# A change to a kernel

A Trainium2 kernel in raw Bass. Each change is traced through the code before it is run; then its result is given, and at the end why.

## The inputs

From the reference program:

~~~python
D_MODEL = 2048
BATCH = 1
SEQ = 256
DEPTH = 2
CHUNK = 64
N_META = 16
N_MIXERS = 2
N_S5_LAYERS = (DEPTH + 1) // 2
N_ATT_LAYERS = DEPTH // 2
EPS = 1e-6
S5_WIDTH = D_MODEL // 2
S5_GROUP = 16
S5_GROUPS = S5_WIDTH // S5_GROUP
S5_STATE = 64
DT_MIN = 1e-3
DT_MAX = 1e-1
HEAD_DIM = 64
N_HEADS = D_MODEL // HEAD_DIM
N_KV = N_HEADS // 8
GQA = N_HEADS // N_KV
Q_WIDTH = N_HEADS * HEAD_DIM
KV_WIDTH = N_KV * HEAD_DIM
WINDOW = 128
WINDOW_CHUNKS = WINDOW // CHUNK
REL_BUCKETS = 32
REL_MAX_DIST = 128
D_FF = 4 * D_MODEL
kernel_name = "hybrid_s5_swa_sink_streaming_trunk"
~~~

The reference program's inputs, by name, type and shape:

~~~text
x: float32 [1, 256, 2048]
meta_tokens: float32 [16, 2048]
norm_mix_gain: float32 [2, 2048]
norm_mlp_gain: float32 [2, 2048]
s5_w_in: float32 [1, 2048, 1024]
s5_log_dt: float32 [1, 64]
s5_a_re: float32 [1, 64, 64]
s5_a_im: float32 [1, 64, 64]
s5_b_re: float32 [1, 64, 64, 16]
s5_b_im: float32 [1, 64, 64, 16]
s5_c_re: float32 [1, 64, 16, 64]
s5_c_im: float32 [1, 64, 16, 64]
s5_d: float32 [1, 1024]
s5_w_glu: float32 [1, 1024, 1024]
s5_b_glu: float32 [1, 1024]
s5_w_out: float32 [1, 1024, 2048]
attn_w_qkv: float32 [1, 2048, 2560]
attn_q_gain: float32 [1, 64]
attn_k_gain: float32 [1, 64]
attn_sinks: float32 [1, 32]
attn_w_o: float32 [1, 2048, 2048]
rel_bias_table: float32 [32, 32]
mlp_w1: float32 [2, 2048, 8192]
mlp_w2: float32 [2, 8192, 2048]
~~~

## The kernel

This version passes the check below. Parts that the changes do not touch are left out, as marked.

~~~python
import math
from contextlib import ExitStack
import numpy as np
import concourse.bass as bass
from concourse import mybir
F32, F32R, I32 = mybir.dt.float32, mybir.dt.float32r, mybir.dt.int32
ACT, ALU, AX = mybir.ActivationFunctionType, mybir.AluOpType, mybir.AxisListType
D, NMETA, SEQ = 2048, 16, 256
L = NMETA + SEQ
KT = D // 128
EPS = 1e-6
WIDTH, GROUPS, GCH, STATE = D // 2, 64, 16, 64
CT = WIDTH // 128
PAIRS = GROUPS // 2
CHUNKS = L // 2
HD, NH, NKV = 64, 32, 4
CHUNK, NC = 64, SEQ // 64
HEADS = NH // NKV
KEYS = 2 * CHUNK + NMETA
MH = NMETA // 2
WIN = slice(MH, MH + 2 * CHUNK)
BLOCK = CHUNK + NMETA
RING = 4
# ... lines 24 to 35 left out
W2_ORDER = [(0, 0), (0, 1), (1, 0), (1, 1), (0, 2), (0, 3), (1, 2), (1, 3)] + [(g, j) for g in (2, 3) for j in range(4)]
W2_BANK = [4, 6, 0, 2]
ENDS = ({7: 0, 15: 1, 19: 2, 23: 3, 27: 4, 31: 5},
        {7: 0, 15: 1, **{16 + k: 2 + g for k, (g, j) in enumerate(W2_ORDER) if j == 3}})
# ... lines 40 to 44 left out
V_GAIN, V_D, V_BGLU, V_QG, V_KG, NVEC = 0, 64, 72, 80, 81, 82
# ... lines 46 to 67 left out
def trunk(nc, x, meta, g_mix, g_mlp, w_in, log_dt, a_re, a_im, b_re, b_im, c_re, c_im, d_skip,
# ... lines 69 to 72 left out
    def sem(name):
        if name not in sems:
            sems[name] = ctx.enter_context(nc.semaphore(name))
        return sems[name]
# ... lines 77 to 85 left out
    META_ENDS = [[KEYS, 4], [MH + 2 * CHUNK, 2], [1, MH]]
# ... lines 87 to 94 left out
    with ctx:
        h = sb("h", [128, KT, L])
        raw = sb("raw", [128, RING, 2, 512])
# ... lines 98 to 107 left out
        acc = ctx.enter_context(nc.psum_tensor("acc", [128, 8, 512], F32))
# ... lines 109 to 112 left out
        whi = at(WS, "whi", [128, RING, 2, 512], F32R)
        wlo = at(WS + 16384, "wlo", [128, RING, 2, 512], F32R)
        hg_hi = at(HG, "hg_hi", [128, KT, L], F32R)
        hg_lo = at(HG + 17408, "hg_lo", [128, KT, L], F32R)
        a_hi = at(A0, "a_hi", [128, CT, L], F32R)
        a_lo = at(A0 + 8704, "a_lo", [128, CT, L], F32R)
# ... lines 119 to 126 left out
        g_hi, g_lo = gt[:, :, 0, :], gt[:, :, 1, :]
# ... lines 128 to 138 left out
        tb = at(AR + 29440, "tb", [128, 2, CHUNKS])
# ... lines 140 to 166 left out
        qn = at(AR + 38912, "qn", [128, 4, SEQ])
        kk = at(AR + 43008, "kk", [128, NKV, (NC + 1) * BLOCK + NMETA])
        qmean = at(AR + 49664, "qmean", [128, SEQ])
# ... lines 170 to 175 left out
        qsq = at(AR + 63552, "qsq", [128, 4, SEQ])
        o_sb = at(AR + 67648, "o_sb", [128, KT, SEQ])
        vpad = at(AR + 67648, "vpad", [128, 2, NMETA + CHUNK + SEQ])
# ... lines 179 to 185 left out
        o_hi = at(HG, "o_hi", [128, KT, SEQ], F32R)
        o_lo = at(HG + 17408, "o_lo", [128, KT, SEQ], F32R)
        hg3 = at(AR + 17408, "hg3", [128, 2, KT, L], F32R)
        hg3_hi, hg3_lo = hg3[:, 0, :, :], hg3[:, 1, :, :]
        gained = [(hg_hi, hg_lo)] * 3 + [(hg3_hi, hg3_lo)]
        def y_of(i):
            return acc[:, 6 + i % 2, 0:L].rearrange("p (r c) -> p r c", r=2)
        out_rows = at(HG, "out_rows", [128, 2, D])
        bias_dram = nc.dram_tensor("bias_by_distance", (NH, NREL), F32, kind="Internal").ap()
        s_raw = [sem(f"raw_landed{k}") for k in range(RING)]
        block = ctx.enter_context(nc.Block())
        def half(h0, i):
            return h0 if i is None else h0 + 32 * i
        def load_half(sp, h0, i, src):
            if h0 >= RING:
                sp.wait_ge(sem("lo_split"), half(h0 - RING + 1, i))
            else:
                sp.wait_ge(sem("in_used"), N_IN - RING + h0 + 1)
            sp.dma_start(raw[:, h0 % RING, :, :], src).then_inc(s_raw[h0 % RING], 16)
        def split_hi(act, h0, i=None):
            k = h0 % RING
            n = 16 * ((N_IN + h0) // RING + 1)
            act.wait_ge(s_raw[k], n if i is None else n + 16 * (32 // RING) * i)
            if h0 >= RING:
                act.wait_ge(sem("half_used"), half(h0 - RING + 1, i))
            nc.scalar.activation(whi[:, k, :, :], raw[:, k, :, :], ACT.Copy).then_inc(sem("hi_split"), 1)
        def split_lo(dve, h0, i=None):
            k = h0 % RING
            dve.wait_ge(sem("hi_split"), half(h0 + 1, i))
            nc.vector.tensor_tensor(wlo[:, k, :, :], raw[:, k, :, :], whi[:, k, :, :],
                                    ALU.subtract).then_inc(sem("lo_split"), 1)
        def mm_half(pe, h0, i, bset, xh, xl, kt, cols, first, last, packed=False, midway=None):
            pe.wait_ge(sem("lo_split"), half(h0 + 1, i))
            k, n_tok = h0 % RING, cols.stop - cols.start
            for t in range(2):
                if t == 1 and midway:
                    midway()
                for j, (w, xx) in enumerate(((whi, xh), (whi, xl), (wlo, xh))):
                    for n in range(4):
                        o = acc[:, bset + n // 2, SEQ * (n % 2):SEQ * (n % 2 + 1)] if packed \
                            else acc[:, 4 * bset + n, 0:n_tok]
                        m = nc.tensor.matmul(o, w[:, k, t, 128 * n:128 * n + 128], xx[:, kt + t, cols],
                                             start=first and t == 0 and j == 0 and not (packed and n % 2),
                                             stop=last and t == 1 and j == 2, skip_group_check=packed)
            m.then_inc(sem("half_used"), 1)
        ALLT, REAL = slice(0, L), slice(NMETA, L)
        def mm_group(pe, h0, i, g0, gi, xh, xl, halves, cols, ready=None):
            if g0 >= 2:
                pe.wait_ge(sem("group_out"), g0 - 1 if gi is None else g0 - 1 + 6 * gi)
            for j in range(halves):
                if ready:
                    ready(j)
                mm_half(pe, h0 + j, i, g0 % 2, xh, xl, 2 * j, cols, j == 0, j == halves - 1)
        def norm_act(act, k, g, cols, written):
            act.wait_ge(*written)
            for t in range(4 * g, 4 * g + 4):
                last = nc.scalar.activation(gained[k][0][:, t, cols], h[:, t, cols], ACT.Copy,
                                            scale=vecs[:, V_GAIN + 16 * k + t:V_GAIN + 16 * k + t + 1])
            last.then_inc(sem("hg_hi_ready"), 1)
# ... lines 245 to 248 left out
        def norm_dve(dve, k, g, cols):
            dve.wait_ge(sem("hg_hi_ready"), 4 * (k - 1) + g + 1)
            for t in range(4 * g, 4 * g + 4):
                last = nc.vector.scalar_tensor_tensor(
# ... lines 253 to 255 left out
            last.then_inc(sem("hg_ready"), 1)
# ... lines 257 to 262 left out
        def norm_pe(pe, k, bank, cols):
            n = cols.stop - cols.start
            pe.wait_ge(sem("ssq_ready"), 4 * k)
            nc.tensor.matmul(acc[:, bank, 0:n], ones, sq6[:, SSQ[3][2], cols], start=True,
# ... lines 267 to 278 left out
            dve.wait_ge(sem("stat_ready"), k + 1)
            nc.vector.tensor_scalar(var[:, cols], acc[:, STAT_BANK[k], 0:n], 1.0 / D, EPS, ALU.mult,
                                    ALU.add).then_inc(sem("var_ready"), 1)
        def norm_root_dve(dve, k, cols):
            dve.wait_ge(sem("rs0_ready"), k)
            link(nc.vector.tensor_copy(rstd[:, cols], rs0[:, cols]))
            newton(rstd[:, cols], var[:, cols], rs0[:, cols])
        def norm_rstd_dve(dve, k, cols):
            norm_var_dve(dve, k, cols)
            norm_root_dve(dve, k, cols)
        def norm_rstd_act(act, k, cols):
            act.wait_ge(sem("var_ready"), k)
            nc.scalar.activation(rs0[:, cols], var[:, cols], ACT.Ln).then_inc(sem("ln_ready"), 1)
            act.wait_ge(sem("ln_ready"), k)
            nc.scalar.activation(rs0[:, cols], rs0[:, cols], ACT.Exp, scale=-0.5).then_inc(sem("rs0_ready"), 1)
        STAT_BANK = [4, 4 * ((G_MLP0 + 1) % 2), 4 * ((G_QKV + 1) % 2), 4 * ((G_MLP1 + 1) % 2)]
        def mlp_pe(pe, H, G, layer, c, cols):
            h0, g0 = H + 32 * c, G + 6 * c
            atok = slice(0, cols.stop - cols.start)
            k = 1 + 2 * layer
            for g in range(2):
                def ready(j):
                    if c == 0 and g == 0 and j % 2 == 0:
                        pe.wait_ge(sem("hg_ready"), 4 * (k - 1) + j // 2 + 1)
                    if c == 0 and g == 0 and j == 6:
                        pe.wait_ge(sem("group_out"), g0)
                        norm_pe(pe, k, STAT_BANK[k], cols)
                if c == 0 and g == 1:
                    pe.wait_ge(sem("var_ready"), k)
                mm_group(pe, h0 + 8 * g, None, g0 + g, None, *gained[k], 8, cols, ready)
            for g in range(4):
                def ready(j):
                    if g == 0 and j % 2 == 0:
                        pe.wait_ge(sem("a_ready"), 16 * layer + 2 * c + j // 2 + 1)
                mm_group(pe, h0 + 16 + 4 * g, None, g0 + 2 + g, None, a_hi, a_lo, 4, atok, ready)
# ... lines 314 to 326 stand in the diff
            for g in range(2):
                def ready(j):
                    if c == 0 and g == 0 and j % 2 == 0:
                        pe.wait_ge(sem("hg_ready"), 8 + j // 2 + 1)
                    if c == 0 and g == 0 and j == 6:
                        pe.wait_ge(sem("group_out"), g0)
                        norm_pe(pe, 3, STAT_BANK[3], REAL)
                if c == 0 and g == 1:
                    pe.wait_ge(sem("var_ready"), 3)
                pe.wait_ge(sem("group_out"), g0 + (2 * g - 2 if c else g - 1))
# ... lines 337 to 343 stand in the diff
                if j == 0 and c == 0:
                    for tb in range(2):
                        for t in range(4):
                            nc.tensor.matmul(acc[:, bank + tb, 128 * t:128 * t + 128],
                                             h[:, 4 * g + t, NMETA + 128 * tb:NMETA + 128 * tb + 128], ident,
                                             start=t == 0, stop=False, is_transpose=True, skip_group_check=True)
                if g == 0 and j % 2 == 0:
                    pe.wait_ge(sem("a_ready"), 16 + 2 * c + j // 2 + 1)
# ... lines 352 to 364 stand in the diff
            k = 1 + 2 * layer
            def a_count(m):
                return 16 * layer + 2 * c + m if i is None else 16 * layer + m + 2 * i
            def low(g):
                dve.wait_ge(sem("a_hi_ready"), a_count(g + 1))
                nc.vector.tensor_tensor(a_lo[:, 4 * g:4 * g + 4, 0:n], asq[:, :, 0:n],
                                        a_hi[:, 4 * g:4 * g + 4, 0:n], ALU.subtract).then_inc(sem("a_ready"), 1)
            for j in range(32):
                ends = ENDS[layer].get(j)
# ... lines 374 to 380 stand in the diff
                            dve.wait_ge(sem("a_sq_ready"), a_count(ends))
                        if layer:
                            dve.wait_ge(sem("low_part"), a_count(ends) - 15)
                            nc.vector.tensor_tensor(rbuf[:, :, 0:n], rbuf[:, :, 0:n], src,
                                                    ALU.add).then_inc(sem("both_parts"), 1)
                            dve.wait_ge(sem("both_parts"), a_count(ends) - 15)
                            src = rbuf[:, :, 0:n]
                        nc.vector.scalar_tensor_tensor(
                            out=rbuf[:, :, 0:n], in0=src, scalar=0.0,
                            in1=view(rstd[:, cols], [[0, 4], [1, n]]),
                            op0=ALU.max, op1=ALU.mult).then_inc(sem("group_out"), 1)
                    else:
                        g = ends - 2
                        dve.wait_ge(sem("group_out"), g0 + ends - 5 if i is None else g0 + ends - 5 + 6 * i)
                        if layer:
                            src = acc[:, W2_BANK[g]:W2_BANK[g] + 2, :]
# ... lines 397 to 403 stand in the diff
                if h0 + j + RING < H_END:
                    split_lo(dve, h0 + j + RING, i)
                if ends in (0, 1):
                    low(ends)
                if last_chunk and ends is not None and ends >= 2 and layer == 0:
                    norm_dve(dve, 2, ends - 2, ALLT)
        def bias_load(eng, k):
            bd = bias_dram
            if k < 2:
                eng.dma_start(bias_w[64 * k:64 * k + 64, :, :],
                              bass.AP(bd.tensor, REL0 - 2 * CHUNK + 1,
                                      [[1, 64], [NREL, NH], [1, 128]])).then_inc(sem("bias_landed"), 16)
            else:
                pr, par = (k - 2) // 2, k % 2
                first = REL0 - NMETA - CHUNK * (2 * pr + par + 1) + 1
                eng.dma_start(bias_m[64 * par:64 * par + 64, pr, :, :],
                              bass.AP(bd.tensor, first, [[1, 64], [NREL, NH], [1, NMETA]])).then_inc(sem("bias_landed"), 16)
        def mlp_act(act, H, G, layer, c, i, cols, last_chunk):
            h0, g0 = (H + 32 * c, G + 6 * c) if i is None else (H, G)
            n = cols.stop - cols.start
            for j in range(32):
                ends = ENDS[layer].get(j)
                if ends == 0 and i is None and c == 0:
                    norm_rstd_act(act, 1 + 2 * layer, cols)
                if h0 + j + RING < H_END:
                    split_hi(act, h0 + j + RING, i)
                if layer == 0 and c == 0 and i is None and j in BIAS_AFTER:
                    if j == BIAS_AFTER[0]:
                        act.wait_ge(sem("bias_stored"), 16)
                        act.wait_ge(sem("g_ready"), CT)
                    bias_load(act, BIAS_AFTER.index(j))
                if ends in (0, 1):
                    cnt = 16 * layer + ends + (2 * c if i is None else 2 * i)
                    if layer:
                        low = 4 * ((g0 + ends) % 2)
                        act.wait_ge(sem("half_used"), half(h0 + j + 1, i))
# ... lines 440 to 442 left out
                    act.wait_ge(sem("group_out"), g0 + ends + 1 if i is None else g0 + ends + 1 + 6 * i)
                    if layer or c or ends or i is not None:
# ... lines 445 to 447 left out
                    nc.scalar.activation(a_hi[:, 4 * ends:4 * ends + 4, 0:n], asq[:, :, 0:n],
                                         ACT.Copy).then_inc(sem("a_hi_ready"), 1)
                if last_chunk and ends is not None and ends >= 2 and layer == 0:
                    norm_act(act, 2, ends - 2, ALLT, (sem("group_out"), g0 + ends + 1))
# ... lines 452 to 454 left out
        ANGLE_PART = [slice(0, 8), slice(8, PAIRS)]
        def P(k):
            return prm[:, k, :]
        def raw_in(k, cols=256):
# ... lines 459 to 463 left out
        def _(sp):
            sp.dma_start(prow[:, 0, :], a_re[0].rearrange("(q g) p -> q (g p)", g=2)).then_inc(sem("par_landed"), 16)
            sp.dma_start(prow[:, 1, :], a_im[0].rearrange("(q g) p -> q (g p)", g=2)).then_inc(sem("par_landed"), 16)
            sp.dma_start(dtrow[:, :], log_dt[0].rearrange("(q g) -> q g", g=2)).then_inc(sem("par_landed"), 16)
            def x_block(b):
                for tb in range(2):
                    sp.dma_start(xs[:, tb, 512 * b:512 * b + 512],
                                 x[0, 128 * tb:128 * tb + 128, 512 * b:512 * b + 512]).then_inc(sem(f"x_landed{b}"), 16)
            def in_weights(k):
                if k < RING:
                    src, dst = w_in[0][512 * k:512 * k + 512, 0:256], raw_in(k)
                else:
                    sp.wait_ge(sem("in_used"), k - RING + 1)
                    src = w_in[0][1024 * (k % 2):1024 * (k % 2) + 1024, 64 * (k - k % 2):64 * (k - k % 2) + 128]
                    dst = raw_in(k % RING, 128)
                sp.dma_start(dst, src.rearrange("(t p) n -> p t n", p=128)).then_inc(s_raw[k % RING], 16)
            sp.dma_start(ms[:, :], meta).then_inc(sem("ms_landed"), 16)
            x_block(0)
            in_weights(0)
            x_block(1)
            for part, b in enumerate((b_re, b_im)):
                sp.dma_start(braw[:, part, :], b[0].rearrange("(q g) p c -> q (g p c)", g=2)).then_inc(sem("b_landed"), 16)
            in_weights(1)
            sp.dma_start(ms2[:, :], bass.AP(meta.tensor, meta.offset,
                                            [[D // 8, 8], [D, NMETA], [1, D // 8]])).then_inc(sem("ms2_landed"), 16)
            x_block(2)
            in_weights(2)
            x_block(3)
            for k in range(3, N_IN):
                in_weights(k)
            def stream(h0, w, n_groups, halves, col0=0):
                for g in range(n_groups):
                    for j in range(halves):
                        src = w[256 * j:256 * j + 256, col0 + 512 * g:col0 + 512 * g + 512]
                        load_half(sp, h0 + halves * g + j, None, src.rearrange("(t p) n -> p t n", p=128))
            def stream_mlp(H, layer):
                with sp.Fori(0, 8) as c:
                    for g in range(2):
                        for j in range(8):
                            src = w1[layer, 256 * j:256 * j + 256, bass.ds(c * 1024 + 512 * g, 512)]
                            load_half(sp, H + 8 * g + j, c, src.rearrange("(t p) n -> p t n", p=128))
                    for k, (g, j) in enumerate(W2_ORDER if layer else [(g, j) for g in range(4) for j in range(4)]):
                        src = w2[layer, bass.ds(c * 1024 + 256 * j, 256), 512 * g:512 * g + 512]
                        load_half(sp, H + 16 + k, c, src.rearrange("(t p) n -> p t n", p=128))
            stream(H_GLU, w_glu[0], 2, 4)
            stream(H_OUT, w_out[0], 4, 4)
            stream_mlp(H_MLP0, 0)
            stream(H_QKV, w_qkv[0], 1, 8, D)
            stream(H_QKV + 8, w_qkv[0], 4, 8)
            for k, (g, j) in enumerate(WO_ORDER):
# ... lines 514 to 524 stand in the diff
            def warm_up(n):
                for _ in range(n):
                    nc.tensor.matmul(acc[:, 0, 0:128], warm[:, :], warm[:, :], start=True, stop=True)
            pe.wait_ge(sem("warm_ready"), 1)
            warm_up(4)
            pe.wait_ge(sem("ident_landed"), 16)
            pe.wait_ge(sem("dt_spread"), 1)
            for k in range(3):
                m = tr(acc[:, 6, PAIRS * k:PAIRS * (k + 1)], prow[:, k, :], ident[0:PAIRS, 0:PAIRS])
            m.then_inc(sem("par_tr"), 1)
            pe.wait_ge(sem("gain_landed"), 16)
            tr(acc[:, 7, 0:KT], vrow[0:KT, :], ident[0:KT, 0:KT]).then_inc(sem("gain_tr"), 1)
            def x_unit(n):
                if n == 0:
                    pe.wait_ge(sem("ms_landed"), 16)
                if n % 2 == 0:
                    pe.wait_ge(sem(f"x_landed{n // 2}"), 32)
                if n >= 2:
                    pe.wait_ge(sem("x_out"), n - 1)
                for t in range(2):
                    k, bank = 2 * n + t, 2 + 2 * (n % 2) + t
                    tr(acc[:, bank, 0:NMETA], ms[:, 128 * k:128 * k + 128], ident[0:NMETA, 0:NMETA])
                    for tb in range(2):
                        m = tr(acc[:, bank, NMETA + 128 * tb:NMETA + 128 * tb + 128],
                               xs[:, tb, 128 * k:128 * k + 128], ident)
                m.then_inc(sem("x_tr"), 1)
            def b_turn(part):
                pe.wait_ge(sem("b_landed"), 32)
                pe.wait_ge(sem("start_out"), part + 1)
                for c in range(GCH):
                    m = tr(acc[:, 6 + part, PAIRS * c:PAIRS * (c + 1)], braw[:, part, c::GCH],
                           ident[0:PAIRS, 0:PAIRS])
                m.then_inc(sem("b_tr"), 1)
            def c_turn(part):
                pe.wait_ge(sem(f"c_landed{part}"), 16 * 8)
                pe.wait_ge(sem("x_out"), 8)
# ... lines 561 to 571 left out
            def in_half(k):
# ... lines 573 to 579 left out
                pe.wait_ge(s_raw[k % RING], 16 * (k // RING + 1))
                for t in range(8):
                    m = nc.tensor.matmul(acc[:, IN_BANK[i], 0:L], raw_in(k % RING, 128)[:, t, :],
# ... lines 583 to 635 left out
            for tb in range(2):
                nc.tensor.matmul(acc[:, 4, NMETA + 128 * tb:NMETA + 128 * tb + 128], ones, dssq[:, tb, :],
                                 start=True, stop=True, skip_group_check=True)
            nc.tensor.matmul(acc[:, 4, 0:NMETA], ones[0:NMETA, :], dssq[0:NMETA, 2, 0:NMETA], start=True, stop=True,
                             skip_group_check=True).then_inc(sem("stat_ready"), 1)
# ... lines 641 to 643 left out
            def responses(power, tiles, last=False):
# ... lines 645 to 650 left out
                for i in tiles:
                    for part in range(2):
                        for q in range(4):
                            m = nc.tensor.matmul(acc[32 * q:32 * q + 32, power, GCH * i:GCH * i + GCH],
# ... lines 655 to 657 left out
                                                 skip_group_check=True)
                if power == 0 and tiles.stop == CT:
                    pe.wait_ge(sem("skip_ready"), 1)
                    nc.tensor.matmul(acc[:, 0, 0:128], ident, skip[:, :, :].rearrange("p i c -> p (i c)"),
                                     start=False, stop=True, skip_group_check=True)
                if last:
                    m.then_inc(sem("kd_tr"), 1)
            def s5_in(i):
# ... lines 666 to 670 left out
                for part in range(2):
                    for r in range(2):
                        for a in range(4):
                            rows = slice(32 * a, 32 * a + 32)
                            m = nc.tensor.matmul(acc[:, 2 + a, CHUNKS * part:CHUNKS * (part + 1)],
                                                 wb[rows, i, 1 - r, part, :], u[rows, i, r::2],
                                                 start=part == 0 and r == 0, stop=r == 1,
                                                 skip_group_check=True)
                m.then_inc(sem("v_ready"), 1)
            def s5_out(i):
                bank = 6 + i % 2
                if i == 0:
                    pe.wait_ge(sem("kd_ready"), 1)
                if i < 2:
                    pe.wait_ge(sem("u_out"), u_count(i + 2))
                if i >= 2:
                    pe.wait_ge(sem("gh_ready"), i - 1)
                for r, power, s in ((0, 0, 0), (1, 1, 0), (1, 0, 1)):
                    nc.tensor.matmul(acc[:, bank, CHUNKS * r:CHUNKS * (r + 1)], kd[:, power, i, :],
                                     u[:, i, s::2], start=r == 0, stop=False, skip_group_check=True)
                if i == 0:
                    pe.wait_ge(sem("ca_ready"), 2)
                pe.wait_ge(sem("zs_ready"), i + 1)
                for zz, parts in ((zs, (1, 0)), (zc, (0, 1))):
                    if zz is zc:
                        pe.wait_ge(*((sem("zc_ready"), i + 1) if i < CT - 1 else (sem("zc_last"), 1)))
                    for r, k in ((0, 0), (0, 1), (1, 0), (1, 1)):
                        part = parts[k]
                        for a in range(4):
                            m = nc.tensor.matmul(
                                acc[32 * a:32 * a + 32, bank, CHUNKS * r + 1:CHUNKS * (r + 1)],
                                ca[:, r, part, i, 32 * a:32 * a + 32], zz[i % 2][:, k, CHUNKS * a:CHUNKS * (a + 1) - 1],
                                start=False, stop=zz is zc and k == 1, skip_group_check=True)
                m.then_inc(sem("y_ready"), 1)
            def glu_part(j, n0):
                pe.wait_ge(sem("g_ready"), 2 * j + 2)
                pe.wait_ge(sem("lo_split"), H_GLU + j + 1)
# ... lines 708 to 716 stand in the diff
                    m.then_inc(sem("half_used"), 1)
            responses(0, range(3))
            s5_in(0)
            responses(0, range(3, CT))
            responses(1, range(CT), last=True)
            s5_in(1)
            in_half(6)
            in_half(7)
            beside = {1: (8,), 2: (9, 10), 3: (11, 12), 4: (13, 14), 5: (15,)}
            for i in range(1, CT - 2):
                s5_in(i + 1)
                s5_out(i - 1)
                for k in beside[i]:
                    in_half(k)
            s5_out(CT - 3)
            s5_in(CT - 1)
            glu_part(0, 0)
            glu_part(1, 0)
            s5_out(CT - 2)
            glu_part(0, 2)
            glu_part(1, 2)
            s5_out(CT - 1)
            for j in (2, 3):
                glu_part(j, 0)
                glu_part(j, 2)
            pe.wait_ge(sem("g_ready"), CT)
            mm_group(pe, H_GLU + 4, None, G_GLU + 1, None, g_hi, g_lo, 4, ALLT)
            for g in range(4):
                def ready(j):
                    if g == 0:
                        pe.wait_ge(sem("z_ready"), j + 1)
                mm_group(pe, H_OUT + 4 * g, None, G_OUT + g, None, a_hi, a_lo, 4, ALLT, ready)
            for c in range(8):
                mlp_pe(pe, H_MLP0, G_MLP0, 0, c, ALLT)
            def kv_stats():
                pe.wait_ge(sem("group_out"), G_QKV + 1)
# ... lines 753 to 762 left out
            def q_stat(n):
# ... lines 764 to 766 left out
                for t in range(4):
                    m = nc.tensor.matmul(acc[32 * t:32 * t + 32, 2, 0:SEQ], block64[:, 0::4], qsq[:, t, :],
                                         start=True, stop=True, skip_group_check=True)
                m.then_inc(sem("q_stat"), 1)
            def q_turn(n):
                pe.wait_ge(sem("q_mean"), n + 1)
                for pr in range(2):
                    m = tr(acc[:, 2, SEQ + 128 * pr:SEQ + 128 * pr + 128], qmean[:, 128 * pr:128 * pr + 128], ident)
                m.then_inc(sem("q_turned"), 1)
            def scores(s):
# ... lines 777 to 783 left out
                for t in range(4):
                    for par in range(2):
                        rows = slice(64 * par, 64 * par + 64)
                        bank, col = (4 + par, KEYS * t) if t < 3 else (6 + par, 2 * KEYS)
                        for cp in range(2):
                            c = 2 * pr + cp
                            keys = kk[rows, n, BLOCK * c:BLOCK * c + 2 * (BLOCK + MH)]
                            m = nc.tensor.matmul(
                                acc[64 * cp:64 * cp + 64, bank, col:col + KEYS].rearrange("p (b k) -> p b k", b=2),
                                qn[rows, t, CHUNK * c:CHUNK * c + CHUNK],
                                keys.rearrange("p (b k) -> p b k", b=2)[:, :, 0:KEYS // 2],
                                start=True, stop=True, skip_group_check=True)
# ... lines 796 to 810 left out
            def values(s):
# ... lines 812 to 815 left out
                halves = [slice(64 * par, 64 * par + 64) for par in range(2)]
                for cp in range(2):
                    for par in range(2):
                        o = acc[halves[par], 7, :].rearrange("p (t c q) -> p t c q", t=4, c=2)[:, :, cp, :]
                        nc.tensor.matmul(o, vw[:, 2 * pr + cp, n, :],
                                         ptw[:, par::2, CHUNK * cp:CHUNK * cp + CHUNK],
                                         start=cp == 0, stop=False, skip_group_check=True)
                for t in range(4):
                    for par in range(2):
                        m = nc.tensor.matmul(acc[halves[par], 7, 128 * t:128 * t + 128], vm[:, n, 2 * t + par, :],
                                             ptm[:, :], start=False, stop=True, skip_group_check=True)
# ... lines 827 to 841 left out
            for g in range(5):
# ... lines 843 to 846 left out
                if g == 1:
                    pe.wait_ge(sem("group_out"), G_QKV)
                if g >= 3:
                    pe.wait_ge(sem("group_out"), G_QKV + g)
                if g == 2:
                    pe.wait_ge(sem("kv_read"), 1)
                def ready(j):
                    if g == 0 and j % 2 == 0:
                        pe.wait_ge(sem("hg_ready"), 4 + j // 2 + 1)
                    if g == 0 and j == 6:
                        pe.wait_ge(sem("group_out"), G_QKV)
# ... lines 858 to 861 left out
                for j in range(8):
# ... lines 863 to 870 left out
                    mm_half(pe, H_QKV + 8 * g + j, None, 4 if g == 1 else 0, hg_hi, hg_lo, 2 * j, REAL, j == 0, j == 7, True,
# ... lines 872 to 874 left out
                    elif g >= 2:
                        attend(g - 2, j)
            values(5)
            for k, (g, j) in enumerate(WO_ORDER):
                if j == 0:
                    if g == 0:
                        pe.wait_ge(sem("group_out"), G_WO)
                    if g == 1:
                        pe.wait_ge(sem("s_read"), 8)
                    if g == 2:
                        pe.wait_ge(sem("group_out"), G_WO + 1)
                if k == 0:
                    pe.wait_ge(sem("o_first"), 1)
                elif g == 0 and (j == 1 or j % 2 == 0):
                    pe.wait_ge(sem("o_ready"), j // 2 + 1)
                mm_half(pe, H_WO + k, None, WO_BANK[g], o_hi, o_lo, 2 * j, slice(0, SEQ), j == 0, j == 7, True,
# ... lines 891 to 896 left out
        def _(act):
# ... lines 898 to 911 left out
            def turns(src, dst_half, dst_full, ready, done):
                act.wait_ge(sem(ready), 1)
                nc.scalar.activation(dst_full, src, ACT.Sin, scale=SIN_FULL)
                nc.scalar.activation(dst_half, src, ACT.Sin, scale=SIN_FULL / 2).then_inc(sem(done), 1)
            def spread(dst, src, ready, n, done):
                act.wait_ge(sem(ready), n)
                for g in range(2):
                    ps = slice(64 * g, 64 * g + 64)
                    op = nc.scalar.activation(dst[ps, :, :].rearrange("p k (q g c) -> p k q g c", g=2, c=GCH)[:, :, :, g, :],
                                              src[ps, :, :, :], ACT.Copy)
# ... lines 922 to 925 left out
            def squares(part):
                act.wait_ge(sem("sums_zero"), 1)
                for b in range(2):
                    cols = slice(1024 * part, 1024 * part + 1024)
# ... lines 930 to 1007 left out
            for i in range(CT):
# ... lines 1009 to 1014 left out
                nc.scalar.activation(tb[:, :, :], y_of(i), ACT.Square, scale=math.sqrt(0.044715)).then_inc(sem("ysq_ready"), 1)
                act.wait_ge(sem("t_made"), i + 1)
                nc.scalar.activation(thb[:, :, :], tb[:, :, :], ACT.Tanh, scale=math.sqrt(2 / math.pi)).then_inc(sem("th_ready"), 1)
# ... lines 1018 to 1022 left out
                nc.scalar.activation(view(g_hi[:, i, :], BY_CHUNK), ghb[:, :, :], ACT.Copy, scale=0.5).then_inc(sem("g_hi_ready"), 1)
# ... lines 1024 to 1026 left out
            for j in range(8):
                if j % 4 == 3:
                    g = j // 4
                    act.wait_ge(sem("half_used"), H_GLU + j + 1)
# ... lines 1031 to 1037 left out
                    for q in range(2):
                        act.wait_ge(*((sem("group_out"), G_GLU + g + 1) if q else (sem("gate_out"), g + 1)))
                        nc.scalar.activation(a_hi[:, 4 * g + 2 * q:4 * g + 2 * q + 2, :], rbuf[:, 2 * q:2 * q + 2, :], ACT.Copy,
                                             scale=0.5).then_inc(sem("z_hi_ready"), 1)
                split_hi(act, H_GLU + j + RING)
            for j in range(16):
                split_hi(act, H_OUT + j + RING)
                if j % 4 == 3:
                    norm_act(act, 1, j // 4, ALLT, (sem("group_out"), G_OUT + j // 4 + 1))
# ... lines 1047 to 1055 left out
            def q_squares(n):
                act.wait_ge(sem("group_out"), G_QKV + 2 + n)
                nc.scalar.activation(qsq[:, :, :], qn[:, :, :], ACT.Square).then_inc(sem("qsq_ready"), 1)
            def exps(s):
# ... lines 1060 to 1064 left out
                for half_ in range(2):
                    act.wait_ge(sem("max_ready"), 2 * s + half_ + 1)
                    hs = slice(4 * half_, 4 * half_ + 4)
# ... lines 1068 to 1078 left out
            def out_rows(s):
# ... lines 1080 to 1083 left out
            def out_hi(n):
                act.wait_ge(sem("o_out"), 2 * n + 2)
                if n == 0:
                    act.wait_ge(sem("half_used"), H_WO)
                    nc.scalar.activation(o_hi[:, 0:2, :], o_sb[:, 0:2, :], ACT.Copy).then_inc(sem("o_hi_first"), 1)
                rows = (slice(None), slice(4 * n if n else 2, 4 * n + 4))
                nc.scalar.activation(o_hi[rows], o_sb[rows], ACT.Copy).then_inc(sem("o_hi_ready"), 1)
            def attend(n, j):
# ... lines 1092 to 1096 left out
                if j == 6:
                    out_rows(2 * n)
                    turned(2 * n + 1)
            for j in range(40):
                if j == 6:
                    norm_rstd_act(act, 2, ALLT)
                if j % 8 == 0 and j >= 24:
                    out_rows(2 * (j // 8 - 3) + 1)
# ... lines 1105 to 1108 left out
                split_hi(act, H_QKV + j + RING)
                g = j // 8
                if j == 7:
                    act.wait_ge(sem("group_out"), G_QKV + 1)
# ... lines 1113 to 1120 left out
            out_rows(5)
            out_hi(2)
            for j in range(32):
                split_hi(act, H_WO + j + RING)
                if j < 8:
                    attend(3, j)
                if j == 8:
                    out_rows(7)
                    out_hi(3)
                if j in WO_ENDS:
                    norm_act(act, 3, WO_ENDS[j], REAL, (sem("group_out"), G_WO + WO_ENDS[j] + 1))
            mlp_act(act, H_MLP1, G_MLP1, 1, 0, None, REAL, False)
            with act.Fori(1, 7) as c:
                mlp_act(act, H_MLP1, G_MLP1, 1, None, c, REAL, False)
            mlp_act(act, H_MLP1, G_MLP1, 1, 7, None, REAL, True)
        @block.gpsimd
        def _(pool):
            tt = nc.gpsimd.tensor_tensor
            rows = [(V_GAIN + 16 * k, (g_mix, g_mlp)[k % 2][k // 2].rearrange("(a b) -> a b", b=128)) for k in (1, 2, 3)]
            rows += [(V_D, d_skip[0].rearrange("(a b) -> a b", b=128)),
                     (V_BGLU, b_glu[0].rearrange("(a b) -> a b", b=128))]
            for r0, src in rows:
                pool.dma_start(vrow[r0:r0 + src.shape[0], :], src).then_inc(sem("vec_landed"), 16)
# ... lines 1144 to 1149 left out
            for part, c in enumerate((c_re, c_im)):
                for t in range(4):
                    for g in range(2):
                        src = c[0].rearrange("(t q g) c p -> t g q c p", t=4, g=2)[t, g]
                        pool.dma_start(craw[:, part, t, 64 * g:64 * g + 64], src).then_inc(sem(f"c_landed{part}"), 16)
# ... lines 1155 to 1190 left out
        def _(dve):
# ... lines 1192 to 1197 left out
            for k, turn in enumerate((SIN_FULL / 2, 0.5, -SIN_FULL / 4)):
# ... lines 1199 to 1206 left out
            def exp_exact(dst, src):
                x_, k_, r_, q_ = P(T0), P(T1), P(T2), P(T3)
                link(ts(x_, src, -87.0, 88.0, ALU.max, ALU.min))
# ... lines 1210 to 1220 left out
                link(stt(out=dst, in0=q_, scalar=1.0, in1=P(T4), op0=ALU.add, op1=ALU.mult))
            def to_nearest(dst, src, magic=MAGIC):
                link(ts(dst, src, magic, magic, ALU.add, ALU.subtract))
# ... lines 1224 to 1320 left out
            def scale(dst, src, swapped, re, im, sign, done):
# ... lines 1322 to 1324 left out
                tt(dst[:, :, :, :], src, f_re, ALU.mult)
                link(tt(btmp[:, :, :, :], swapped, f_im, ALU.mult))
                tt(dst[:, :, :, :], dst[:, :, :, :], btmp[:, :, :, :], ALU.add).then_inc(sem(done), 1)
# ... lines 1328 to 1429 left out
            def s5_cubic(i):
                dve.wait_ge(sem("ysq_ready"), i + 1)
                stt(out=tb[:, :, :], in0=tb[:, :, :], scalar=1.0, in1=y_of(i), op0=ALU.add,
# ... lines 1433 to 1436 left out
            def s5_low(i):
                dve.wait_ge(sem("g_hi_ready"), i + 1)
                stt(out=view(g_lo[:, i, :], BY_CHUNK), in0=ghb[:, :, :], scalar=0.5, in1=view(g_hi[:, i, :], BY_CHUNK),
# ... lines 1440 to 1465 left out
            for j in range(8):
                if j % 4 == 3:
# ... lines 1468 to 1471 left out
                    link(tt(asq[:, :, :], g_hi[:, 4 * g:4 * g + 4, :], g_lo[:, 4 * g:4 * g + 4, :], ALU.add))
                    for q in range(2):
                        part = slice(2 * q, 2 * q + 2)
                        dve.wait_ge(sem("glu_tanh"), 2 * g + q + 1)
                        stt(out=rbuf[:, part, :], in0=rbuf[:, part, :], scalar=1.0, in1=asq[:, part, :],
                            op0=ALU.add, op1=ALU.mult).then_inc(sem("group_out") if q else sem("gate_out"), 1)
                    for q in range(2):
                        dve.wait_ge(sem("z_hi_ready"), 2 * g + q + 1)
                        tiles = slice(4 * g + 2 * q, 4 * g + 2 * q + 2)
                        stt(out=a_lo[:, tiles, :], in0=rbuf[:, 2 * q:2 * q + 2, :], scalar=0.5,
                            in1=a_hi[:, tiles, :], op0=ALU.mult, op1=ALU.subtract).then_inc(sem("z_ready"), 1)
                split_lo(dve, H_GLU + j + RING)
            def residual(G, g, cols):
                n = cols.stop - cols.start
                dst = h[:, 4 * g:4 * g + 4, cols]
                tt(dst, dst, acc[:, 4 * ((G + g) % 2):4 * ((G + g) % 2) + 4, 0:n], ALU.add).then_inc(sem("group_out"), 1)
            for j in range(16):
                if j % 4 == 3:
                    dve.wait_ge(sem("half_used"), H_OUT + j + 1)
                    residual(G_OUT, j // 4, ALLT)
                split_lo(dve, H_OUT + j + RING)
# ... lines 1493 to 1498 left out
            def q_mean(n):
                dve.wait_ge(sem("q_stat"), n + 1)
                ts(qmean[:, :], acc[:, 2, 0:SEQ], EPS, None, ALU.add).then_inc(sem("q_mean"), 1)
            def q_root(n):
                dve.wait_ge(sem("q_turned"), n + 1)
                var_q, root, t = small[:, 14:16, :], small[:, 12:14, :], small[:, 16:18, :]
                v.tensor_copy(var_q, acc[:, 2, SEQ:].rearrange("p (c h x) -> p c h x", c=2, h=HEADS)[:, :, :, 0]
# ... lines 1506 to 1523 left out
            def softmax_max(s, half_):
                n, pr, b = s // 2, s % 2, 6 * (s % 2)
                hs = slice(4 * half_, 4 * half_ + 4)
# ... lines 1527 to 1531 left out
                ends = view(p, META_ENDS)
                link(tt(ends, ends, bias_m[:, pr, first:first + 4, :].rearrange("p h (b k) -> p h b k", b=2), ALU.add))
# ... lines 1534 to 1540 left out
            def softmax_den(s, half_):
                b = 6 * (s % 2)
                hs = slice(4 * half_, 4 * half_ + 4)
# ... lines 1544 to 1554 left out
            def out_low(n):
# ... lines 1556 to 1559 left out
                rows = (slice(None), slice(4 * n if n else 2, 4 * n + 4))
                tt(o_lo[rows], o_sb[rows], o_hi[rows], ALU.subtract).then_inc(sem("o_ready"), 1)
# ... lines 1562 to 1586 left out
            for j in range(40):
# ... lines 1588 to 1590 left out
                if j % 8 == 7:
                    dve.wait_ge(sem("half_used"), H_QKV + j + 1)
                    b = 4 * ((G_QKV + g) % 2)
                    if g == 0:
                        tt(kvb[:, :, :], acc[:, b:b + 4, 0:L], view(rstd[:, :], [[0, 4], [1, L]]),
                           ALU.mult).then_inc(sem("group_out"), 1)
                        dve.wait_ge(sem("group_out"), G_QKV + 1)
# ... lines 1598 to 1602 left out
                    else:
# ... lines 1604 to 1606 left out
                        tt(qn[:, :, :].rearrange("p t (c q) -> p (t c) q", q=CHUNK)[:, :, ::-1],
                           acc[:, FIRST_Q:FIRST_Q + 2, :].rearrange("p b (c q) -> p (b c) q", q=CHUNK),
                           view(rstd[:, REAL], [[0, 4], [1, SEQ]]), ALU.mult).then_inc(sem("group_out"), 1)
# ... lines 1610 to 1619 left out
                split_lo(dve, H_QKV + j + RING)
# ... lines 1621 to 1632 left out
                if j in (11, 12, 13):
                    for n in ((0, 1), (2,), (3,))[j - 11]:
                        ps = slice(64 * (n % 2), 64 * (n % 2) + 64)
# ... lines 1636 to 1649 left out
            for j in range(32):
                if j in WO_ENDS:
                    g = WO_ENDS[j]
                    dve.wait_ge(sem("half_used"), H_WO + j + 1)
                    dst = h[:, 4 * g:4 * g + 4, REAL]
                    tt(dst, dst, acc[:, WO_BANK[g]:WO_BANK[g] + 2, :].rearrange("p b (t n) -> p (b t) n", t=2),
                       ALU.add).then_inc(sem("group_out"), 1)
# ... lines 1657 to 1662 left out
                split_lo(dve, H_WO + j + RING)
# ... lines 1664 to 1667 left out
                if j in WO_ENDS:
                    norm_dve(dve, 3, WO_ENDS[j], REAL)
            mlp_dve(dve, H_MLP1, G_MLP1, 1, 0, None, REAL, False)
            with dve.Fori(1, 7) as c:
                mlp_dve(dve, H_MLP1, G_MLP1, 1, None, c, REAL, False)
            mlp_dve(dve, H_MLP1, G_MLP1, 1, 7, None, REAL, True)
# ... lines 1674 to 1676 left out
def kernel(**inputs):
# ... lines 1678 to 1686 left out
    args.append(nc.dram_tensor("out", (1, SEQ, D), F32, kind="ExternalOutput").ap())
# ... lines 1688 to 1690 left out
~~~

## The check

Each version is built for the chip and then run in the instruction-level simulator with its race detector on. The run must end, and the outputs must be finite and agree with the reference within bounds. A version can fail by a data race, a semaphore race, a deadlock, NaN or inf, wrong values, a read of memory that it has not written, or a refusal by the build. The simulator fills memory that was never written with NaN and refuses most reads of bytes that still belong to an earlier tile.

## Change 1, to the kernel above

~~~diff
--- before.py
+++ after.py
@@ -314,13 +314,13 @@
         def mm_wide(pe, h0, bset, kt, first, last):
             pe.wait_ge(sem("lo_split"), h0 + 1)
             k = h0 % RING
-            for n in range(4):
-                for t in range(2):
-                    cols = slice(128 * n, 128 * n + 128)
-                    nc.tensor.matmul(acc[:, 4 * bset + n, :], whi[:, k, t, cols], hg3[:, :, kt + t, REAL],
+            for t in range(2):
+                for n in range(4):
+                    nc.tensor.matmul(acc[:, 4 * bset + n, :], whi[:, k, t, 128 * n:128 * n + 128], hg3[:, :, kt + t, REAL],
                                      start=first and t == 0, stop=False, skip_group_check=True)
-                    m = nc.tensor.matmul(acc[:, 4 * bset + n, 0:SEQ], wlo[:, k, t, cols], hg3_hi[:, kt + t, REAL],
-                                         start=False, stop=last and t == 1, skip_group_check=True)
+                for n in range(4):
+                    m = nc.tensor.matmul(acc[:, 4 * bset + n, 0:SEQ], wlo[:, k, t, 128 * n:128 * n + 128],
+                                         hg3_hi[:, kt + t, REAL], start=False, stop=last and t == 1, skip_group_check=True)
             m.then_inc(sem("half_used"), 1)
         def mlp1_pe(pe, c):
             h0, g0 = H_MLP1 + 32 * c, G_MLP1 + 6 * c
@@ -337,7 +337,7 @@
                 for j in range(8):
                     ready(j)
                     mm_wide(pe, h0 + 8 * g + j, (g0 + g) % 2, 2 * j, j == 0, j == 7)
-            for kk_, (g, j) in enumerate(W2_ORDER):
+            for kk_, (g, j) in enumerate(W2_ORDER[:12] if c == 7 else W2_ORDER):
                 bank = W2_BANK[g]
                 if j == 0:
                     pe.wait_ge(sem("group_out"), g0 + 1 + g // 2)
@@ -352,13 +352,29 @@
                 pe.wait_ge(sem("lo_split"), h0 + 16 + kk_ + 1)
                 k = (h0 + 16 + kk_) % RING
                 for t in range(2):
-                    for tb in range(2):
-                        rows = slice(128 * tb, 128 * tb + 128)
-                        for n, (xx, w) in enumerate(((a_hi, whi), (a_lo, whi), (a_hi, wlo))):
-                            m = nc.tensor.matmul(acc[:, bank + tb, :], xx[:, 2 * j + t, rows], w[:, k, t, :],
+                    for n, (xx, w) in enumerate(((a_hi, whi), (a_lo, whi), (a_hi, wlo))):
+                        for tb in range(2):
+                            m = nc.tensor.matmul(acc[:, bank + tb, :], xx[:, 2 * j + t, 128 * tb:128 * tb + 128], w[:, k, t, :],
                                                  start=c > 0 and j == 0 and t == 0 and n == 0,
                                                  stop=j == 3 and t == 1 and n == 2, skip_group_check=True)
                 m.then_inc(sem("half_used"), 1)
+            if c == 7:
+                pe.wait_ge(sem("group_out"), g0 + 2)
+                for tb in range(2):
+                    rows = slice(128 * tb, 128 * tb + 128)
+                    for j in range(4):
+                        if tb == 0:
+                            pe.wait_ge(sem("lo_split"), h0 + 28 + j + 1)
+                        k = (h0 + 28 + j) % RING
+                        for t in range(2):
+                            for n, (xx, w) in enumerate(((a_hi, whi), (a_lo, whi), (a_hi, wlo))):
+                                m = nc.tensor.matmul(acc[:, W2_BANK[3] + tb, :], xx[:, 2 * j + t, rows], w[:, k, t, :],
+                                                     start=j == 0 and t == 0 and n == 0,
+                                                     stop=j == 3 and t == 1 and n == 2, skip_group_check=True)
+                        if tb:
+                            m.then_inc(sem("half_used"), 1)
+                    if tb == 0:
+                        m.then_inc(sem("first_rows"), 1)
         def mlp_dve(dve, H, G, layer, c, i, cols, last_chunk):
             h0, g0 = (H + 32 * c, G + 6 * c) if i is None else (H, G)
             n = cols.stop - cols.start
@@ -374,7 +390,11 @@
                 if ends is not None:
                     if ends == 0 and i is None and c == 0:
                         norm_rstd_dve(dve, k, cols)
-                    dve.wait_ge(sem("half_used"), half(h0 + j + 1, i))
+                    split_end = layer and last_chunk and ends == 5
+                    if split_end:
+                        dve.wait_ge(sem("first_rows"), 1)
+                    else:
+                        dve.wait_ge(sem("half_used"), half(h0 + j + 1, i))
                     src = acc[:, 4 * ((g0 + ends) % 2):4 * ((g0 + ends) % 2) + 4, 0:n]
                     if ends < 2:
                         if layer or ends or i is not None or c:
@@ -397,7 +417,11 @@
                             dst = out_rows[:, :, 512 * g:512 * g + 512]
                         else:
                             dst = h[:, 4 * g:4 * g + 4, cols]
-                        if layer and i is None and c == 0:
+                        if split_end:
+                            nc.vector.tensor_tensor(dst[:, 0, :], dst[:, 0, :], src[:, 0, :], ALU.add).then_inc(sem("row_out"), 1)
+                            dve.wait_ge(sem("half_used"), h0 + 32)
+                            nc.vector.tensor_tensor(dst[:, 1, :], dst[:, 1, :], src[:, 1, :], ALU.add).then_inc(sem("row_out"), 1)
+                        elif layer and i is None and c == 0:
                             nc.vector.tensor_copy(dst, src).then_inc(sem("group_out"), 1)
                         else:
                             nc.vector.tensor_tensor(dst, dst, src, ALU.add).then_inc(sem("group_out"), 1)
@@ -514,11 +538,14 @@
                 src = w_o[0, 256 * j:256 * j + 256, 512 * g:512 * g + 512]
                 load_half(sp, H_WO + k, None, src.rearrange("(t p) n -> p t n", p=128))
             stream_mlp(H_MLP1, 1)
-            for g in range(4):
+            for g in range(3):
                 sp.wait_ge(sem("group_out"), G_MLP1 + 44 + g + 1)
                 sp.dma_start(out[0].rearrange("(b p) n -> p b n", p=128)[:, :, 512 * g:512 * g + 512],
                              out_rows[:, :, 512 * g:512 * g + 512]).then_inc(sem("out_landed"), 16)
-            sp.wait_ge(sem("out_landed"), 4 * 16)
+            for tb in range(2):
+                sp.wait_ge(sem("row_out"), tb + 1)
+                sp.dma_start(out[0, 128 * tb:128 * tb + 128, 1536:], out_rows[:, tb, 1536:]).then_inc(sem("out_landed"), 16)
+            sp.wait_ge(sem("out_landed"), 5 * 16)
         @block.tensor
         def _(pe):
             tr = nc.tensor.transpose
@@ -708,9 +735,9 @@
                 if j == 0:
                     pe.wait_ge(*((sem("v_read"), CT) if n0 else (sem("u_out"), u_count(CT - 1))))
                 k = (H_GLU + j) % RING
-                for n in range(n0, n0 + 2):
-                    for t in range(2):
-                        for p, (w, xx) in enumerate(((whi, g_hi), (whi, g_lo), (wlo, g_hi))):
+                for t in range(2):
+                    for p, (w, xx) in enumerate(((whi, g_hi), (whi, g_lo), (wlo, g_hi))):
+                        for n in range(n0, n0 + 2):
                             m = nc.tensor.matmul(acc[:, n, 0:L], w[:, k, t, 128 * n:128 * n + 128], xx[:, 2 * j + t, :],
                                                  start=j == 0 and t == 0 and p == 0, stop=j == 3 and t == 1 and p == 2)
                 if n0:
~~~

### Trace

1. The hunks in order:
   - `mm_wide`: the loops go from n outer, t inner to t outer with two n loops. Banks 4*bset+0..3, `half_used`.
   - `mlp1_pe`: for c == 7 only 12 entries of `W2_ORDER` run in the loop.
   - W2 loop: `tb` becomes innermost. A new tail for c == 7 runs group 3 one row block at a time, on banks 2 and 3, with `half_used` and new `first_rows`.
   - `mlp_dve` head: a new `split_end` swaps the wait.
   - `mlp_dve` body: two adds into `out_rows`, new `row_out`.
   - SP: three grouped output DMAs plus two row DMAs, `out_landed` 80.
   - `glu_part`: n becomes innermost, banks n0 and n0+1.

2. `mm_wide`. With first=True, t=0, n=0..3: each wide matmul has start=True on its own bank 4*bset+n and writes 2*256 = 512 columns. The four `wlo` matmuls then add onto columns 0:256. At t=1 everything adds. Does any start come after an add in the same bank? Each bank gets exactly one start, at t=0, before its `wlo` matmul. The skill page on PSUM says a start clears the bits of its own bank only, so bank n+1's start leaves bank n alone. `m` is the last instruction issued (t=1, n=3), and the Trainium skill on TensorE states that matmuls complete in program order, so its increment covers the whole half.

3. W2 loop, chunks 0 to 6. For c > 0, j=0, t=0, n=0, start is True for tb=0 and tb=1, one on each bank of the pair. For c=0 no start is given and the transposes opened the banks. Interleaved order such as (0,0),(0,1),(1,0),(1,1),(0,2) uses banks 4-5 and 6-7, which are disjoint. The last `m` is t=1, n=2, tb=1, and all earlier ones precede it. The sums are unchanged.

4. Which entries does `W2_ORDER[:12]` drop? Indices 0..7 are groups 0 and 1, 8..11 are (2,0..3), 12..15 are (3,0..3). Exactly group 3 moves to the tail. `c == 7` needs a Python integer; the existing `start=c > 0` and `if j == 0 and c == 0` already select instructions at build time and the waits use `h0 + 1` without a loop register.

5. Tail, bank ownership. g0 = G_MLP1+42. The former wait for g=3, j=0 was `g0 + 1 + g // 2` = g0+2, and the tail waits for the same value. It means that both W1 groups of chunk 7 have been evacuated, the second one from banks 0..3. Group 2 of W2 sits in banks 0,1, and `W2_BANK[3]` = 2 gives banks 2,3. Start falls once for bank 2 (tb=0, j=0, t=0, n=0) and once for bank 3.

6. Tail, ring slots. Halves h0+28..h0+31 occupy all four slots and are kept through both passes. Could the ring stall because `half_used` is late? Half h0+31 needs `half_used` ≥ h0+28 in `split_hi`, which group 2's last half provides. Half h0+28 needs h0+25. Its load needs only `lo_split` of the half before it in the slot. So no weight of the tail depends on a tail increment. Could something refill a slot during tb=1? The SP stream for layer 1 ends with this chunk, and `split_hi`/`split_lo` are guarded by `h0 + j + RING < H_END`. The definition of `H_END` is left out, but a larger value would already wait for loads that the stream does not issue. The tb=1 pass needs no new wait, since the tb=0 pass on the same queue waited for `lo_split` h0+29..h0+32.

7. DVE against the tail: a cycle? At j=27, ends=4, DVE waits for `half_used` h0+28, adds group 2, then issues `split_lo(h0+31)`. PE needs that for tb=0, j=3. DVE then runs j=28..30 without splits or ends and waits at j=31 for `first_rows`. PE raises it after tb=0, j=3, then issues tb=1 with no dependence on DVE. All waits point backwards.

8. Counts. `half_used` reaches h0+28 after group 2; tb=1 adds one per j, giving h0+32, which is the second DVE wait. tb=0 increments nothing there. `first_rows` is on the final matmul of tb=0, j=3, so in-order completion makes bank 2 complete.

9. Does the DVE read meet a PE write in one bank? `src` is `acc[:, 2:4, :]`. `src[:, 0, :]` is bank 2, while PE writes bank 3. The PSUM skill page allows different banks at once. `src[:, 1, :]`, bank 3, is read only after `half_used` h0+32. ACT reads PSUM in this chunk only for ends 0 and 1, finished before g0+2.

10. DVE read-after-write on `out_rows`. The line `dve.wait_ge(sem("group_out"), g0 + ends - 5 ...)` stays ahead: g0+0, which is chunk 6's increment for ends=5 (g0-6+6). Both halves of columns 1536:2048 are therefore visible. The two adds touch rows blocks 0 and 1 and do not overlap. Each has one PSUM input of 512 fp32 and one SBUF input, which is legal.

11. Does removing the last `group_out` increment starve anyone? Chunk 7 now ends at g0+5 = G_MLP1+47. SP waits for +45, +46, +47, which ends 2, 3, 4 give. The only printed waiter for +48 was SP's g=3 turn, now removed. For layer 0, `split_end` is 0, so every count there stays.

12. Are the `row_out` waits ambiguous? DVE alone increments it, twice, with the second increment also behind the `half_used` wait. Values 1 and 2 are met only by the first and second add on the FIFO queue. The DMAs read `out_rows[:, tb, 1536:]`, [128, 512], into rows 128*tb..+128, columns 1536:2048, the matching shape. The three others cover 0:1536. Five DMAs at 16 give 80, the full sum, so no partial count can satisfy the final wait. On SP the name `out_rows` is the SBUF tensor; the function of that name is local to ACT.

13. Both new semaphores come from `sem(name)`, created once and shared. The total count cannot be formed from the printed lines; two more are small growth.

14. `glu_part`. For j=0, t=0, p=0, start falls on banks n0 and n0+1 once each. For j=3, t=1, p=2, stop falls once each. The last `m` is n=n0+1, and `half_used` rises only with n0=2, after the n0=0 pass of the same half on the same queue. The waits above the loops are untouched. The groups open at once are in separate banks, so no bits are cleared across them.

15. Weighing: no fault was found on any schedule. The riskiest new access is DVE reading bank 2 while PE is still accumulating group 3 into bank 3. It is closed by `m.then_inc(sem("first_rows"), 1)` on the last tb=0 matmul and by the second wait `dve.wait_ge(sem("half_used"), h0 + 32)` before bank 3. The forecast is a pass.

Verdict before the run: it passes the check (chance of passing: 93 in 100).

### Result

The version passed the check. It also gave the right result on a Trainium2 chip.

## Why change 1 passed

A near version failed with a data race:

~~~text
PsumBankConflict: PSUM bank conflict (core 0): DVE READ(acc) and the earlier PE WRITE(acc) both use PSUM bank 3, partitions 0-31, and nothing orders them: the earlier instruction is PE instruction #13254 and engine DVE is only synchronized with PE instructions through #13234.
Prior Instruction I-15097 :  PE Matmult out=[dt.float32@acc_set+1536:[[4096, 128], [1, 512]]] in=[dt.float32r@whi_set+3072:[[4096, 128], [1, 512]], dt.float32r@a_lo_set+1760:[[2176, 128], [1, 128]]] start_tensor_calc=False stop_tensor_calc=False tile_size=(128, 128) tile_position=(0, 0) 
[cut]
~~~

From that version to this one:

~~~diff
--- before.py
+++ after.py
@@ -338,5 +338,5 @@
                     ready(j)
                     mm_wide(pe, h0 + 8 * g + j, (g0 + g) % 2, 2 * j, j == 0, j == 7)
-            for kk_, (g, j) in enumerate(W2_ORDER[:28] if c == 7 else W2_ORDER):
+            for kk_, (g, j) in enumerate(W2_ORDER[:12] if c == 7 else W2_ORDER):
                 bank = W2_BANK[g]
                 if j == 0:
~~~

The risk is DVE reading banks 2 and 3 while PE still fills bank 3. Bank 2 is released by `first_rows`, set on the last tb=0 matmul. Bank 3 is released by `dve.wait_ge(sem("half_used"), h0 + 32)`. That value protects only if the tail's tb=1 pass produces it. `W2_ORDER[:12]` leaves group 3 out of the loop, so `half_used` stands at h0+28 before the tail and reaches h0+32 on the tail's last matmul. TensorE matmuls complete in order (skill page).

`W2_ORDER` has 16 entries, so the near version's `[:28]` cut nothing. Group 3 ran in the loop as well, `half_used` was already h0+32 before the tail, and the second DVE wait held nothing back. DVE was then ordered only by `first_rows`.

The message fits: offset 1536 is bank 3, `whi_set+3072` is slot 3 with t=0, and `a_lo_set+1760` is 6*272+128, so j=3, t=0, n=1, tb=1. PE #13254 is 20 after #13234. That matmul is the 20th of the tb=1 pass (18 for j=0..2, then 2), so #13234 is likely the one carrying `first_rows`. The rule that engines on one bank and quadrant must be ordered is in the message and the PSUM skill page.

The trace in hindsight. The forecast was right. Step 8 decided it: `half_used` is h0+28 after group 2, "tb=0 increments nothing there", and tb=1 brings h0+32. Step 4 supplied the needed base by counting that `[:12]` drops exactly group 3. Step 9 then named the bank that the near version lost. Step 5's "the second one from banks 0..3" rests on the left-out value of G_MLP1, though the printed wait `g0 + 1 + g // 2` with `W2_BANK` supports it. Step 6 leans on the left-out `H_END`, and step 13 could not total the semaphores. The passing check settles both for the simulator and build; the right result on the chip agrees.

To carry over. When a block is moved out of a loop into a tail and a consumer waits on a shared count, check by the list's real length that the loop drops exactly those entries, so that the awaited value is first reached by the tail's last instruction.
